# A change to a kernel

A Trainium2 kernel in raw Bass. Each change is traced through the code before it is run; then its result is given, and at the end why.

## The inputs

From the reference program:

~~~python
D_MODEL = 1024
BATCH = 1
SEQ = 512
DEPTH = 2
MEM_LEN = 256
N_MIXERS = 2
N_A = (DEPTH + N_MIXERS - 1) // N_MIXERS
N_B = DEPTH // N_MIXERS
ROPE_THETA = 10000.0
NORM_EPS = 1e-6
DA_HEADS = D_MODEL // 128
DA_QK_DIM = 64
DA_V_DIM = 2 * DA_QK_DIM
DA_Q_BLOCK = 128
DB_PAIRS = ((128, 1), (512, 4), (2048, 16))
DB_SLOTS = 8
DB_HEAD_DIM = 128
DB_Q_BLOCK = 64
XA_HEADS = 4
XA_HEAD_DIM = D_MODEL // XA_HEADS
D_FF = 4 * D_MODEL
kernel_name = 'hybrid_diff_dilated_encoder'
_drawn_inputs = setup_inputs
def setup_inputs(seed: int = 0) -> dict:
    key = jax.random.key(seed)
    ks = jax.random.split(key, 24)
    def gain(k, shape):
        return 1.0 + 0.05 * jax.random.normal(k, shape, jnp.float32)
    def weight(k, shape, fan_in):
        return jax.random.normal(k, shape, jnp.float32) * (fan_in ** -0.5)
    D = D_MODEL
    da_w = DA_HEADS * DA_V_DIM
    db_w = len(DB_PAIRS) * DB_SLOTS * DB_HEAD_DIM
    xa_w = XA_HEADS * XA_HEAD_DIM
    x = jax.random.normal(ks[0], (BATCH, SEQ, D), jnp.float32)
    mem = jax.random.normal(ks[1], (BATCH, MEM_LEN, D), jnp.float32)
    positions = (jnp.arange(SEQ, dtype=jnp.int32)[None, :]
                 + jax.random.randint(ks[2], (BATCH, 1), 0, 1024, dtype=jnp.int32))
    return {
        'x': x,
        'mem': mem,
        'positions': positions,
        'mix_pre_g': gain(ks[3], (DEPTH, D)),
        'mix_post_g': gain(ks[4], (DEPTH, D)),
        'da_w_qkv': weight(ks[5], (N_A, D, 3 * da_w), D),
        'da_lambda': 0.1 * jax.random.normal(ks[6], (N_A, 4, DA_QK_DIM), jnp.float32),
        'da_subln_g': gain(ks[7], (N_A, DA_V_DIM)),
        'da_w_o': weight(ks[8], (N_A, da_w, D), da_w),
        'db_w_qkv': weight(ks[9], (N_B, D, 3 * db_w), D),
        'db_w_o': weight(ks[10], (N_B, DB_SLOTS * DB_HEAD_DIM, D), DB_SLOTS * DB_HEAD_DIM),
        'xa_pre_g': gain(ks[11], (DEPTH, D)),
        'mem_g': gain(ks[12], (DEPTH, D)),
        'xa_wq': weight(ks[13], (DEPTH, D, xa_w), D),
        'xa_wkv': weight(ks[14], (DEPTH, D, 2 * xa_w), D),
        'xa_wo': weight(ks[15], (DEPTH, xa_w, D), xa_w),
        'xa_post_g': gain(ks[16], (DEPTH, D)),
        'ffn_pre_g': gain(ks[17], (DEPTH, D)),
        'w_up': weight(ks[18], (DEPTH, D, D_FF), D),
        'w_down': weight(ks[19], (DEPTH, D_FF, D), D_FF),
        'ffn_post_g': gain(ks[20], (DEPTH, D)),
    }
def setup_inputs(seed=0):
    import zlib
    import numpy as np
    out = dict(_drawn_inputs(seed))
    spreads = {}
    factors = {}
    for name, (base, spread) in spreads.items():
        noise = np.random.default_rng([zlib.crc32(name.encode()), seed]).standard_normal(out[name].shape)
        drawn = base * np.exp(spread * noise) if base else spread * noise
        out[name] = __import__('jax').numpy.asarray(drawn.astype(out[name].dtype))
    for name, factor in factors.items():
        out[name] = (out[name] * factor).astype(out[name].dtype)
    return out
~~~

## The kernel

This version passes the check below. Parts that the changes do not touch are left out, as marked.

~~~python
import math
from contextlib import ExitStack
import numpy as np
import concourse.bass as bass
from concourse import mybir
D = 1024
S = 512
MEM = 256
P = 128
KT = D // P
NB = 512
EPS = 1e-6
# ... lines 13 to 28 left out
    for at, dh in ((0, DA_DQ), (2, DB_DH)):
        inv = np.float32(THETA) ** (-np.arange(0, dh, 2, dtype=np.float32) / np.float32(dh))
        row = np.arange(P) % dh
        cols[:, at] = inv.astype(np.float32)[row % (dh // 2)]
        cols[:, at + 1] = np.where(row < dh // 2, 1.0, -1.0)
    return cols
def two_pi_parts():
    parts, rest = [], 2 * math.pi
    for bits in (8, 9, 9):
        e = math.floor(math.log2(rest)) - bits + 1
        part = math.floor(rest / 2.0**e) * 2.0**e
        parts.append(part)
        rest -= part
    return parts + [rest]
def numbered(names, sizes):
    at, n = {}, 0
    for name, size in zip(names, sizes):
        at[name] = n
        n += size
    return at, n
UNITS, TOTAL_UNITS = numbered(
    ["qkv0", "o0", "kv0", "xq0", "xo0", "ff0", "qkv1a", "qkv1b", "o1", "kv1", "xq1", "xo1", "ff1"],
    [6, 2, 4, 2, 2, 2 * CHUNKS + 2, 3 * GROUPS, 3 * GROUPS, 2, 4, 2, 2, 2 * CHUNKS + 2])
SPLIT_NAMES = ["pre0", "o0", "mem0", "xpre0", "xo0", "fpre0", "ff0", "pre1", "o1", "mem1", "xpre1", "xo1",
               "fpre1", "ff1"]
SPLITS, _ = numbered(SPLIT_NAMES, [KT * CHUNKS if n.startswith("ff") else KT for n in SPLIT_NAMES])
STAGED_NAMES = [n for n in SPLIT_NAMES if n[:2] in ("me", "ff")]
STAGED, _ = numbered(STAGED_NAMES, [KT * CHUNKS if n.startswith("ff") else KT for n in STAGED_NAMES])
STAT_NAMES = ["pre0", "mem0", "mix0", "xpre0", "xa0", "fpre0", "ff0",
              "pre1", "mix1", "xpre1", "xa1", "fpre1", "ff1"]
STATS, _ = numbered(STAT_NAMES, [1] * len(STAT_NAMES))
STAT_BEFORE = {"pre0": UNITS["qkv0"] + 1, "mem0": UNITS["o0"], "ff0": UNITS["qkv1a"], "pre1": UNITS["qkv1a"] + 1, "ff1": TOTAL_UNITS}
for _l in "01":
    STAT_BEFORE.update({"mix" + _l: UNITS["kv" + _l], "xpre" + _l: UNITS["xq" + _l] + 1,
                        "xa" + _l: UNITS["ff" + _l], "fpre" + _l: UNITS["ff" + _l] + 1})
PLAN = [(None, None), (None, None), (0, None), (1, None), (None, 0), (2, None), (None, 1), (3, None), (None, 2),
        (4, None), (None, 3), (5, None), (None, 4), (6, None), (None, 5), (7, None),
        (None, 6), (None, 7), (None, 8)]
FIRST_PLANNED = PLAN.index((0, None))
X_LOADS = [(0, 1), (1, 2)] + [(k, k + 2) for k in range(2, KT, 2)]
FIRST_PAIRS = {0: (0,), 2: (1,), 3: (2,), 4: (3,)}
BOUNDARIES = {"xa0": 0, "ff0": 1, "xa1": 2, "ff1": 3}
HALVED = (0, 1, 2)
HALVES = (slice(0, S // 2), slice(S // 2, S))
FRONT, BACK = HALVES
COLUMN_TILE = 32
WARM_MATMULS = 12
FRONT_PAIRS = {1: 1, 3: 2, 6: 3}
LATE_TILES = range(KT // 2, KT)
PRODUCTS = 7
QUARTER = P * HALF
# ... lines 80 to 87 stand in the diff
INPUT_QUARTERS = ((UPPER, FRONT), (LOWER, FRONT), (LOWER, BACK))
SUM_QUARTERS = ((UPPER, FRONT), (UPPER, BACK), (LOWER, BACK), (LOWER, FRONT))
A11, A21, A22 = range(3)
LINE_PAD = 176
LATE_RESTS = ((), (2, 3), (4, 5), ())
REGION = 9 * KT * 256
T1, T3, T2, T4 = range(4)
SUMMED_BY_DVE = {"xpre0": 7, "fpre0": 6, "pre1": 6, "xpre1": 7, "fpre1": 6}
POOLED = {n: SUMMED_BY_DVE.get(n, 4 if n[:2] in ("xa", "ff") else 1 if n == "pre0" else KT) for n in STAT_NAMES}
def summed(name, k=None):
    before = sum(POOLED[n] - 1 for n in STAT_NAMES[:STATS[name]] if (n in SUMMED_BY_DVE) == (name in SUMMED_BY_DVE))
    return before + (POOLED[name] - 1 if k is None else k)
def stat_bank(name):
    return 4 * (STAT_BEFORE[name] % 2) + 3
def banks_out(u, m, ii=0, nb=4):
    return ii * 4 + (4 * (u // 2) + (m + 1) * (4 // nb))
def by_residue(ap):
    return ap.rearrange("p (r l) -> p r l", r=DIL)
def tile_of(ap, t):
    if t < DIL - 1:
        return by_residue(ap)[:, :, 16 + 32 * t:48 + 32 * t]
    return ap.rearrange("p (r c i) -> p r c i", r=DIL, i=16)[:, :, 0::7, :]
def residue(ap, r):
    return ap.rearrange("p (l r) -> p r l", r=DIL)[:, r]
def build(nc, x, mem, positions, gains, consts, lam, subln_g, da_w_qkv, da_w_o, db_w_qkv, db_w_o,
          xa_wq, xa_wkv, xa_wo, w_up, w_down, out):
    f32, f32r, bf16, i32 = mybir.dt.float32, mybir.dt.float32r, mybir.dt.bfloat16, mybir.dt.int32
    ACT = mybir.ActivationFunctionType
    ALU = mybir.AluOpType
    AX = mybir.AxisListType
    def tiles(w):
        return w.rearrange("(r a p) (n c) -> r n p a c", a=2, p=P, c=NB)
    with ExitStack() as ctx:
        def sb(name, shape, dt=f32, scope=ctx):
            return scope.enter_context(nc.sbuf_tensor(name, shape, dt))
        def sem(name):
            return ctx.enter_context(nc.semaphore(name))
        x_sb = sb("x_sb", [P, KT, S])
        y_sb = sb("y_sb", [P, KT, S])
        with ExitStack() as scope:
            sb("quarter_pad", [P, LINE_PAD], scope=scope)
            quarter_hi = sb("quarter_hi", [P, len(INPUT_QUARTERS), HALF, S // 2], f32r, scope=scope)
        act_hi = sb("act_hi", [P, KT, S], f32r)
        with ExitStack() as scope:
            sb("quarter_pad_lo", [P, LINE_PAD], scope=scope)
            quarter_lo = sb("quarter_lo", [P, len(INPUT_QUARTERS), HALF, S // 2], f32r, scope=scope)
        act_lo = sb("act_lo", [P, KT, S], f32r)
        raw = sb("raw", [P, 4, 2, NB])
        w_hi = sb("w_hi", [P, 4, 2, NB], f32r)
        w_lo = sb("w_lo", [P, 4, 2, NB], f32r)
        with ExitStack() as scope:
# ... lines 139 to 196 left out
        sums_at = ((spare, 0), (spare, QUARTER), (spare, 2 * QUARTER)), ((half_row, 0), (half_row, QUARTER), (spare, 3328))
        def mixed_temp(b, n):
            row, at = sums_at[b % 2][n]
            return row[:, at:at + QUARTER].rearrange("p (t c) -> p t c", t=HALF)
        first_sb = spare[:, 1536:1792]
        joined = spare[:, 1792:2304]
        hidden_sb = spare[:, 2304:3328]
        stage_row = stage[:, :, :].rearrange("p n s -> p (n s)")
        def quarters(j):
            return raw[:, j].rearrange("p a c -> p (a c)").rearrange("p (t c) -> p t c", t=HALF)
        def slot(weights, i):
            flat = weights[:, :, :, :].rearrange("p j a c -> p (j a c)")
            return flat[:, i * QUARTER:(i + 1) * QUARTER].rearrange("p (t c) -> p t c", t=HALF)
        def mixed_source(b, i):
            upper, lower = quarters(2 * (b % 2)), quarters(2 * (b % 2) + 1)
            s2, s1, s4 = [mixed_temp(b, n) for n in range(3)]
            return (upper[:, :, 0:P], s2, s1, upper[:, :, P:2 * P], lower[:, :, 0:P], lower[:, :, P:2 * P], s4)[i]
        def of_block(b, per, at, ii=0):
            return ii * (4 * per) + (per * b + at)
        def first_tile(b):
            n = b // 2 % MIXED_UNITS
            return (n // 2 + 1) * KT + 4 * (n % 2) + 2 * (b % 2)
        raw_loaded = [sem(f"raw_loaded{j}") for j in range(4)]
        w_hi_ready = sem("w_hi_ready")
        w_lo_ready = sem("w_lo_ready")
        pair_used = sem("pair_used")
        bank_done = sem("bank_done")
        bank_out = [sem("bank_out0"), sem("bank_out1")]
        hi_ready = sem("hi_ready")
        lo_ready = sem("lo_ready")
        staged = sem("staged")
        sq_ready = sem("sq_ready")
        sq_summed = sem("sq_summed")
        stat_done = sem("stat_done")
        ln_done = sem("ln_done")
        rstd_ready = sem("rstd_ready")
        y_scaled = sem("y_scaled")
        x_ready = sem("x_ready")
        sq_summed_dve = sem("sq_summed_dve")
        y_cleared = sem("y_cleared")
        front_done = sem("front_done")
        share_front = sem("share_front")
        sq_front = sem("sq_front")
        sq_parts = sem("sq_parts")
        sq_gathered = sem("sq_gathered")
        stat_front = sem("stat_front")
        ln_front = sem("ln_front")
        rstd_front = sem("rstd_front")
        y_front = sem("y_front")
        x_front = sem("x_front")
        hi_front = sem("hi_front")
# ... lines 248 to 253 stand in the diff
        first_read = sem("first_read")
        product_joined = sem("product_joined")
        hidden_relu = sem("hidden_relu")
        folded_base = sem("folded_base")
        folded_hi = sem("folded_hi")
        folded_sum = sem("folded_sum")
        folded_lo = sem("folded_lo")
        rope_done = sem("rope_done")
        sub_sq = sem("sub_sq")
        sub_stat = sem("sub_stat")
        sub_ln = sem("sub_ln")
        sub_rstd = sem("sub_rstd")
        sub_y = sem("sub_y")
        cols_done = sem("cols_done")
        cols_read = sem("cols_read")
        tables_scaled = sem("tables_scaled")
        x_loaded = [sem(f"x_loaded{j}") for j in range(len(X_LOADS))]
        gain_loaded = sem("gain_loaded")
        small_loaded = sem("small_loaded")
        mem_loaded = sem("mem_loaded")
        dve_step = sem("dve_step")
        constants = sem("constants")
        phase_ready = sem("phase_ready")
        mask_step = sem("mask_step")
        angles = sem("angles")
        tables = sem("tables")
        lam_sums = sem("lam_sums")
        lam_exp = sem("lam_exp")
        out_done = sem("out_done")
        class Attention:
            def __init__(self, name, heads, blocks, dilated=False, narrow=False, first_bank=0):
                self.heads, self.steps, self.blocks = heads, S // P, blocks
                self.first_bank, self.turned_bank = first_bank, 4 - first_bank
                self.narrow = narrow
                self.dilated = dilated
                self.copies = 3 if dilated else 1
                self.lag = 3 if narrow else 2
                self.n = heads * self.steps
                self.e, self.p = (el_sb, near_sb) if dilated else (ex_sb, pxT_sb) if narrow else (e_sb, pT_sb)
                self.scores = sem(name + "_scores")
                self.taken = sem(name + "_taken")
                self.exps = sem(name + "_exps")
                self.probs = sem(name + "_probs")
                self.mid = sem(name + "_mid")
                self.mids = 0
                self.turned = sem(name + "_turned")
                self.pT = sem(name + "_pT")
                self.weighed = sem(name + "_weighed")
                self.o_out = sem(name + "_o_out")
            def turn_banks(self, n, b):
                return ps[:, self.turned_bank + n % 2, b * P:(b + 1) * P]
# ... lines 305 to 334 left out
        def _(sp):
            def block_read(b, j, ii):
                sp.wait_ge(mixed_lo, of_block(b, PRODUCTS, (P_T4 if j % 2 else P_T3) + 1, ii))
            def load_mixed(layer, n, ii=0, last_unit=None):
                w = w_up[layer].rearrange("(h t p) (b c) -> h b p t c", t=HALF, p=P, c=2 * P)
                for j in range(4):
                    unit_of = MIXED_UNITS * layer + n
# ... lines 342 to 346 left out
                    sp.dma_start(quarters(j), src[0, 0]).then_inc(mixed_loaded[j], 16)
            def load_unit(u, w, row_pair, col, ii=0, pairs=range(4), mixed=None):
                for j in pairs:
                    if mixed is not None:
                        block_read(2 * mixed + j // 2, j, ii)
                    elif u > 0:
# ... lines 353 to 370 left out
            def after_attention(layer, att):
# ... lines 372 to 390 left out
                mixed = MIXED_UNITS * layer
# ... lines 392 to 397 left out
                load_mixed(layer, MIXED_UNITS - 1)
                u += 2 * CHUNKS
                load_unit(u, down, 4 * (CHUNKS - 1), 0, mixed=mixed + MIXED_UNITS - 1)
# ... lines 401 to 421 left out
        def _(pool):
            sums = 0
            def square_sum(name, k, squares):
# ... lines 425 to 429 left out
                nc.gpsimd.tensor_tensor(squares[:, 0, :], squares[:, 0, :], squares[:, k, :],
                                        ALU.add).then_inc(sq_summed, 1)
# ... lines 432 to 439 left out
            def build_masks():
# ... lines 441 to 464 left out
                    fits(ends[:, 0, :], rows, 15, -1, [[0, P]])
                    fits(ends[:, 1, :], rows, -16, 1, [[0, P]])
                    for t in range(last):
                        part, first = mask[:, t, dil], 16 + 32 * t
                        fits(part, rows, RADIUS - first, -1, [[1, P]])
                        fits(part, rows, RADIUS + first, 1, [[-1, P]])
                    low, high = mask[:, last, dil], mask[:, last, 3 * P:4 * P]
                    fits(low, rows, RADIUS, 1, [[-1, P]])
                    fits(low, rows, 15, -1, [[0, P]], fill=0.0)
                    fits(high, rows, RADIUS - 96, -1, [[1, P]])
                    fits(high, rows, -16, 1, [[0, P]], fill=0.0)
                for t in range(1, last):
                    copied(mask[:, t, 0:2 * P], mask[:, 0, 0:2 * P])
                pool.wait_ge(mask_step, steps)
                nc.gpsimd.tensor_tensor(mask[:, last, dil], mask[:, last, dil], mask[:, last, 3 * P:4 * P],
                                        ALU.add).then_inc(mask_step, 1)
                steps += 1
                pool.wait_ge(phase_ready, 1)
                for t in range(DIL):
                    for a in range(2):
                        far = mask[:, t, 3 * P + a * 64:3 * P + (a + 1) * 64].rearrange("p (a b) -> p a b", b=DIL)
                        copied(far, phase4[:, :].rearrange("p (o b) -> p o b", o=1).broadcast_to([P, 16, DIL]))
                assert steps == MASK_STEPS
            def rope_sum(value, parity, dst, n):
                pool.wait_ge(bank_out[parity], value)
                nc.gpsimd.tensor_tensor(dst, dst, half[:, n % 2:n % 2 + 1, :], ALU.add).then_inc(rope_done, 1)
            def by_token(dst):
                return [(dst, lambda ap: ap)]
            def by_residue(dst):
                return [(dst.rearrange("p o (r l) -> p o l r", r=DIL),
                         lambda ap: ap.rearrange("p o (l r) -> p o l r", r=DIL))]
            def by_tile(dst):
                split = (DIL - 1) * P
                return [(dst[:, :, 0:split].rearrange("p o (t r j) -> p (o t) j r", r=DIL, j=32),
                         lambda ap: ap[:, :, 64:64 + split].rearrange("p o (t j r) -> p (o t) j r", r=DIL, j=32)),
                        (dst[:, :, split:S].rearrange("p o (r c i) -> p (o c) i r", r=DIL, i=16),
                         lambda ap: ap.rearrange("p o (c i r) -> p (o c) i r", i=16, r=DIL)[:, 0::7])]
            def rope_sum_placed(value, parity, dst, n, placed):
                pool.wait_ge(bank_out[parity], value)
                for part, source in placed(dst):
                    last = nc.gpsimd.tensor_tensor(part, source(stage[:, n % 2:n % 2 + 1, :]),
                                                   source(half[:, n % 2:n % 2 + 1, :]), ALU.add)
                last.then_inc(rope_done, 1)
            def mixed_sums(layer, n, ii=0):
                for s in range(2):
                    b = 2 * (MIXED_UNITS * layer + n) + s
                    upper, lower = quarters(2 * s), quarters(2 * s + 1)
                    w11, w21, w12, w22 = upper[:, :, 0:P], upper[:, :, P:2 * P], lower[:, :, 0:P], lower[:, :, P:2 * P]
                    loads = ii * 32 + 16 * (MIXED_UNITS * layer + n + 1)
                    pool.wait_ge(mixed_loaded[2 * s], loads)
                    pool.wait_ge(mixed_loaded[2 * s + 1], loads)
# ... lines 516 to 525 stand in the diff
                u = UNITS["qkv0"] + n // 4
                dst = (q0 if n < 8 else k0)[:, n % 8:n % 8 + 1, :]
                rope_sum(banks_out(u, n % 4), u % 2, dst, n)
            for layer in range(2):
                if layer == 0:
                    for k in range(KT):
                        square_sum("mem0", k, mem_sq)
                for k in range(POOLED[f"mix{layer}"]):
                    square_sum(f"mix{layer}", k, sq)
                if layer == 0:
                    build_masks()
                for k in range(POOLED[f"xa{layer}"]):
                    square_sum(f"xa{layer}", k, sq)
                wait_added(pool, 3 * layer + 1, KT - 1)
                pool.wait_ge(rstd_ready, STATS[f"fpre{layer}"] + 1)
                nc.gpsimd.memset(y_sb[:, :, :], 0.0).then_inc(y_cleared, 1)
                pool.wait_ge(folded_lo, FOLDED * (layer + 1))
                mixed_sums(layer, 0)
                with pool.Fori(0, CHUNKS - 2) as c:
                    for n in (1, 2):
                        mixed_sums(layer, n, c)
                mixed_sums(layer, MIXED_UNITS - 1)
                for k in range(POOLED[f"ff{layer}"]):
                    square_sum(f"ff{layer}", k, sq)
                if layer == 0:
                    for name in ("qkv1a", "qkv1b"):
                        u = UNITS[name]
                        def rope_sums(kind, g, ii):
                            for m in range(HALF):
                                rope_sum_placed(banks_out(u + kind, m, ii), (u + kind) % 2,
                                                (k1 if kind % 2 else q1)[:, g, m, :], m,
                                                (by_tile, by_token, by_tile, by_residue)[kind])
                        for kind in range(2):
                            rope_sums(kind, slice(0, 1), 0)
                        with pool.Fori(0, GROUPS - 1) as g:
                            for kind in range(2, 4):
                                rope_sums(kind, bass.ds(g + 1, 1), g)
        @block.scalar
        def _(act):
            def heads_of(g, ii=0, mixed=None):
                act.wait_ge(raw_loaded[g % 4], ii * 32 + 16 * (g // 4 + 1))
                if mixed is not None:
                    act.wait_ge(product_done, of_block(mixed, PRODUCTS, min(2 * (g % 4) + 2, PRODUCTS), ii))
                elif g >= 4:
                    v, j = divmod(g - 4, 4)
                    if j < 3:
                        act.wait_ge(pair_used, ii * 6 + (3 * v + j + 1))
                    else:
                        act.wait_ge(bank_done, ii * 8 + 4 * (v + 1))
                nc.scalar.activation(w_hi[:, g % 4], raw[:, g % 4], ACT.Copy).then_inc(w_hi_ready, 1)
# ... lines 576 to 581 stand in the diff
                    act.wait_ge(product_done, of_block(b - 1, PRODUCTS, i + 1, ii))
                elif i < PRODUCTS - 1:
                    act.wait_ge(pair_used, ii * 6 + (3 * after_unit + i // 2 + 1))
                else:
                    act.wait_ge(bank_done, ii * 8 + (4 * after_unit + 4))
                nc.scalar.activation(slot(w_hi, i), mixed_source(b, i), ACT.Copy).then_inc(mixed_hi, 1)
            def hidden_squares(b, layer, ii=0):
                n = first_tile(b)
                m, tile = n % KT, ii * KT + n
                first, split = STAGED[f"ff{layer}"], SPLITS[f"ff{layer}"]
                act.wait_ge(product_joined, of_block(b, JOINS, JOINS, ii))
                nc.scalar.activation(hidden_sb[:, S // 2:2 * S], hidden_sb[:, S // 2:2 * S], ACT.Relu).then_inc(hidden_relu, 1)
                act.wait_ge(hidden_relu, of_block(b, 1, 1, ii))
                act.wait_ge(first_read, of_block(b, FIRSTS, FIRSTS, ii))
                act.wait_ge(hi_ready, ii * KT + (split + n))
                act.wait_ge(lo_ready, ii * KT + (split + n))
                nc.scalar.activation(stage_row, hidden_sb, ACT.Square).then_inc(staged, 2)
                act.wait_ge(staged, ii * KT + (first + n + 2))
                nc.scalar.activation(ff_hi[:, m:m + 2, :], stage[:, :, :], ACT.Copy).then_inc(hi_ready, 2)
            def mixed_block(b, layer, ii=0, next_unit=None, follows=True):
                bank = ps[:, 4 * (b % 2), 0:S // 2]
                n = first_tile(b)
                for i in range(PRODUCTS):
                    if i in (P_A11, P_A21):
                        act.wait_ge(product_done, of_block(b, PRODUCTS, i + 1, ii))
                    if i == P_A11:
                        if b > 0:
                            act.wait_ge(product_joined, of_block(b - 1, JOINS, 1, ii))
                        nc.scalar.activation(first_sb, bank, ACT.Copy).then_inc(first_read, 1)
                    if i == P_A21:
                        act.wait_ge(staged, ii * KT + (STAGED[f"ff{layer}"] + n))
                        nc.scalar.activation(hidden_sb[:, 0:S // 2], bank, ACT.Relu).then_inc(first_read, 1)
                    if next_unit is None:
                        mixed_head(b + 1, i, ii)
                    elif i in (1, 3):
                        heads_of(4 * next_unit + i // 2, ii, mixed=b)
                    if i == P_T2 and follows:
                        hidden_squares(b - 1, layer, ii)
                if next_unit is not None:
                    hidden_squares(b, layer, ii)
            def unit(u, bank=None, ii=0, nb=4, between=None, done=2,
                     second=2, tables_of=None, first_steps=None, after=None, next_block=None):
                for j in range(2):
                    if 2 + j >= done:
                        heads_of(4 * u + 2 + j, ii, mixed=after)
                    if between:
                        between(j)
                for m in range(5):
                    if m == 0 and next_block is not None:
                        for i in range(PRODUCTS - 1):
                            mixed_head(next_block, i, ii, after_unit=u)
                    elif m == 0 and u + 1 < TOTAL_UNITS:
# ... lines 634 to 638 left out
                    if m == 4 and next_block is not None:
                        mixed_head(next_block, PRODUCTS - 1, ii, after_unit=u)
# ... lines 641 to 857 left out
            for layer in range(2):
# ... lines 859 to 944 left out
                        act.wait_ge(bank_done, 4 * (u + 1) + 4)
                        act.wait_ge(folded_base, KT * (layer + 1))
                        for n, (rows, cols) in enumerate(INPUT_QUARTERS):
                            nc.scalar.activation(quarter_hi[:, n], sq[:, rows, cols], ACT.Copy).then_inc(folded_hi, 1)
                def folded_sums(j):
                    if j == 1:
                        for n, (rows, cols) in enumerate(SUM_QUARTERS):
                            act.wait_ge(folded_sum, 4 * layer + n + 1)
                            nc.scalar.activation(t_hi[:, n], sq[:, rows, cols], ACT.Copy).then_inc(folded_hi, 1)
                unit(u, first_bank, done=4, second=0)
                unit(u + 1, squares_of(1, 0))
                unit(u + 2, None, between=folded_inputs)
                b = 2 * MIXED_UNITS * layer
                unit(u + 3, None, between=folded_sums, next_block=b)
                mixed_block(b, layer, follows=False)
                mixed_block(b + 1, layer)
                with act.Fori(0, CHUNKS - 2) as c:
                    mixed_block(b + 2, layer, c)
                    mixed_block(b + 3, layer, c, next_unit=u + 4)
                    unit(u + 4, None, c, after=b + 3)
                    unit(u + 5, None, c, next_block=b + 4)
                    mixed_block(b + 4, layer, c, follows=False)
                    mixed_block(b + 5, layer, c)
                b += 2 * MIXED_UNITS - 2
                v = u + 2 * CHUNKS
                mixed_block(b, layer)
                mixed_block(b + 1, layer, next_unit=v)
                unit(v, None, after=b + 1, tables_of=1 if layer == 0 else None)
                v += 1
                for j in range(2):
                    heads_of(4 * v + 2 + j)
                    for k in (2 * j, 2 * j + 1):
                        act.wait_ge(bank_out[(v - 1) % 2], banks_out(v - 1, k))
                        nc.scalar.activation(sq[:, k, :], y_sb[:, k, :], ACT.Square).then_inc(sq_ready, 1)
                def share_square_front(k):
                    act.wait_ge(share_front, 4 * layer + k - 3)
                    nc.scalar.activation(sq[:, k, FRONT], y_sb[:, k, FRONT], ACT.Square).then_inc(sq_front, 1)
                def share_square_back(k):
                    act.wait_ge(bank_out[v % 2], banks_out(v, k - 4))
                    nc.scalar.activation(sq[:, k, BACK], y_sb[:, k, BACK], ACT.Square).then_inc(sq_ready, 1)
                boundary(f"ff{layer}", 2, 1 if layer == 0 else None, "mix_pre_g", v,
                         share_square_front, share_square_back, 3)
        @block.vector
        def _(dve):
            steps = 0
            def step(ins):
                nonlocal steps
                steps += 1
                ins.then_inc(dve_step, 1)
                dve.wait_ge(dve_step, steps)
            def rests_of(g, ii=0):
# ... lines 996 to 1002 stand in the diff
            def hidden_rests(b, layer, ii=0):
                n = first_tile(b)
                m = n % KT
                dve.wait_ge(hi_ready, ii * KT + (SPLITS[f"ff{layer}"] + n + 2))
                nc.vector.tensor_tensor(ff_lo[:, m:m + 2, :], stage[:, :, :], ff_hi[:, m:m + 2, :].bitcast(f32),
                                        ALU.subtract).then_inc(lo_ready, 2)
            def mixed_block(b, layer, ii=0, next_unit=None, follows=True):
                banks = [ps[:, 4 * (b % 2) + n, 0:S // 2] for n in range(4)]
                u2, u3 = joined[:, 0:S // 2], joined[:, S // 2:S]
                for i in range(PRODUCTS):
                    if i == 0:
                        mixed_rest(b, PRODUCTS - 1, ii)
                    if i in (P_T2, P_T3, P_A22):
                        dve.wait_ge(product_done, of_block(b, PRODUCTS, i + 1, ii))
                    if i == P_T2:
                        dve.wait_ge(first_read, of_block(b, FIRSTS, 1, ii))
                        if b > 0:
                            dve.wait_ge(product_joined, of_block(b - 1, JOINS, JOINS, ii))
                        nc.vector.tensor_tensor(u2, first_sb, banks[1], ALU.add).then_inc(product_joined, 1)
                    if i == P_T3:
                        dve.wait_ge(product_joined, of_block(b, JOINS, 1, ii))
                        nc.vector.tensor_tensor(u3, u2, banks[3], ALU.add).then_inc(product_joined, 1)
                        dve.wait_ge(product_joined, of_block(b, JOINS, 2, ii))
                        dve.wait_ge(staged, ii * KT + (STAGED[f"ff{layer}"] + first_tile(b)))
                        nc.vector.tensor_tensor(hidden_sb[:, 3 * S // 2:2 * S], u3, banks[2],
                                                ALU.add).then_inc(product_joined, 1)
                    if i == P_A22:
                        nc.vector.tensor_tensor(hidden_sb[:, S // 2:3 * S // 2].rearrange("p (n s) -> p n s", n=2),
                                                u2.rearrange("p (n s) -> p n s", n=1).broadcast_to([P, 2, S // 2]),
                                                ps[:, 4 * (b % 2) + 2:4 * (b % 2) + 4, 0:S // 2],
                                                ALU.add).then_inc(product_joined, 1)
                    if next_unit is None and i >= 1:
                        mixed_rest(b + 1, i - 1, ii)
                    elif next_unit is not None and i in (2, 4):
                        rests_of(4 * next_unit + i // 2 - 1, ii)
                    if i == P_A21 and follows:
                        hidden_rests(b - 1, layer, ii)
                if next_unit is not None:
                    hidden_rests(b, layer, ii)
            def unit(u, bank=None, ii=0, between=None, done=2, ahead=2, second=2, third=None, first_steps=None, next_block=None):
                for j in range(2):
                    if 2 + j >= done:
                        rests_of(4 * u + 2 + j, ii)
                    if between:
                        between(j)
                for m in range(5):
                    if m == 0 and next_block is not None:
                        for i in range(PRODUCTS - 1):
                            mixed_rest(next_block, i, ii)
                    elif m == 0 and u + 1 < TOTAL_UNITS:
                        rests_of(4 * u + 4, ii)
# ... lines 1054 to 1084 left out
            def rest(name, k, dst_lo, hi, source):
                dve.wait_ge(hi_ready, SPLITS[name] + k + 1)
                nc.vector.tensor_tensor(dst_lo, source, hi.bitcast(f32), ALU.subtract).then_inc(lo_ready, 1)
# ... lines 1088 to 1102 left out
            def post_normed(post, layer, gains_name, i):
# ... lines 1104 to 1116 left out
                nc.vector.tensor_tensor(x_sb[:, i, :], x_sb[:, i, :], y_sb[:, i, :],
                                        ALU.add).then_inc(x_ready, 1)
            def normed_rest(name, layer, gains_name, k, x_new):
                x_new(k)
                dve.wait_ge(hi_ready, SPLITS[name] + k + 1)
                nc.vector.scalar_tensor_tensor(act_lo[:, k, :], x_sb[:, k, :], gcol(layer, gains_name, k),
                                               act_hi[:, k, :].bitcast(f32), ALU.mult,
                                               ALU.subtract).then_inc(lo_ready, 1)
            def square_sum(name, k):
                if 1 <= k < POOLED[name]:
# ... lines 1127 to 1129 left out
                    nc.vector.tensor_tensor(sq[:, 0, :], sq[:, 0, :], sq[:, k, :], ALU.add).then_inc(sq_summed_dve, 1)
# ... lines 1131 to 1136 left out
            def post_normed_front(b, post, layer, gains_name, i):
# ... lines 1138 to 1143 left out
                nc.vector.tensor_tensor(x_sb[:, i, FRONT], x_sb[:, i, FRONT], y_sb[:, i, FRONT],
                                        ALU.add).then_inc(x_front, 1)
            def post_normed_back(post, layer, gains_name, i):
# ... lines 1147 to 1159 left out
                nc.vector.tensor_tensor(x_sb[:, i, BACK], x_sb[:, i, BACK], y_sb[:, i, BACK],
                                        ALU.add).then_inc(x_ready, 1)
            def normed_rest_front(b, layer, gains_name, k):
                dve.wait_ge(hi_front, KT * HALVED.index(b) + k + 1)
                nc.vector.scalar_tensor_tensor(act_lo[:, k, FRONT], x_sb[:, k, FRONT], gcol(layer, gains_name, k),
                                               act_hi[:, k, FRONT].bitcast(f32), ALU.mult,
                                               ALU.subtract).then_inc(lo_front, 1)
            def normed_rest_back(post, name, layer, gains_name, k):
                wait_added(dve, post, k)
                dve.wait_ge(hi_ready, SPLITS[name] + k + 1)
                nc.vector.scalar_tensor_tensor(act_lo[:, k, BACK], x_sb[:, k, BACK], gcol(layer, gains_name, k),
                                               act_hi[:, k, BACK].bitcast(f32), ALU.mult,
                                               ALU.subtract).then_inc(lo_ready, 1)
# ... lines 1173 to 1221 left out
            def whole_turns(layer):
# ... lines 1223 to 1226 left out
                step(nc.vector.tensor_scalar(turns, turns, 12582912.0, None, ALU.add))
                step(nc.vector.tensor_scalar(turns, turns, -12582912.0, None, ALU.add))
            def reduced_angles(layer):
                angle, turns, r, cosine = [(angles_sb if layer else y_sb)[:, n, :] for n in range(4)]
                for part in two_pi_parts():
                    step(nc.vector.scalar_tensor_tensor(angle, turns, -part, angle, ALU.mult, ALU.add))
# ... lines 1233 to 1235 left out
                nc.vector.tensor_scalar(cosine, turns, -1.0, math.pi / 2, ALU.mult, ALU.add).then_inc(angles, 1)
# ... lines 1237 to 1271 left out
            def take_masked(a, t, mid):
# ... lines 1273 to 1275 left out
                nc.vector.tensor_tensor_reduce(
                    out=a.e[:, t % 3, 0:w], in0=ps[:, b:b + 2, :].rearrange("p b c -> p (b c)")[:, 0:w],
                    in1=mask[:, t % DIL, :], scale=-DB_DH ** -0.5, scalar=3.0e38, op0=ALU.add, op1=ALU.min,
# ... lines 1279 to 1284 left out
            def probs_diff(a, t, mid):
# ... lines 1286 to 1290 left out
                nc.vector.scalar_tensor_tensor(e[:, 0:S], e[:, 0:S], s[:, 6:7], e[:, S:2 * S], ALU.mult,
                                               ALU.add).then_inc(a.probs, 1)
# ... lines 1293 to 1309 left out
            def prepare():
# ... lines 1311 to 1317 left out
                for n in range(2):
                    nc.vector.tensor_reduce(lam_w[:, n:n + 1], lam_sb[:, 2 * n, :], AX.X, ALU.add).then_inc(lam_sums, 1)
                dve.wait_ge(constants, 4)
                step(nc.vector.tensor_reduce(phase4[:, :], ident[:, :].rearrange("p (a b) -> p b a", b=DIL), AX.X, ALU.add))
                nc.vector.tensor_scalar(phase4[:, :], phase4[:, :], -MASKED, MASKED, ALU.mult,
                                        ALU.add).then_inc(phase_ready, 1)
# ... lines 1324 to 1332 left out
            step(nc.vector.tensor_tensor(lam_w[:, 4:5], lam_w[:, 3:4], lam_w[:, 2:3], ALU.subtract))
            step(nc.vector.tensor_scalar(lam_w[:, 5:6], lam_w[:, 4:5], -LAMBDA_INIT, None, ALU.add))
# ... lines 1335 to 1356 left out
            for layer in range(2):
# ... lines 1358 to 1448 left out
                def square_rest(n, c):
                    dve.wait_ge(hi_ready, c * KT + (split + n + 1))
                    nc.vector.tensor_tensor(ff_lo[:, n, :], stage[:, n % 2, :], ff_hi[:, n, :].bitcast(f32),
                                            ALU.subtract).then_inc(lo_ready, 1)
                def share_of(u, down, c=0):
                    v = u + down
                    def bank(m):
# ... lines 1456 to 1458 left out
                        nc.vector.tensor_tensor(tile, ps[:, 4 * (v % 2) + m, :], tile,
                                                ALU.add).then_inc(bank_out[v % 2], 1)
# ... lines 1461 to 1470 left out
                def inputs_and_sums(j):
                    if j == 1:
                        for n, (rows, cols) in enumerate(INPUT_QUARTERS):
                            dve.wait_ge(folded_hi, FOLDED * layer + n + 1)
                            nc.vector.tensor_tensor(quarter_lo[:, n], sq[:, rows, cols], quarter_hi[:, n].bitcast(f32),
                                                    ALU.subtract).then_inc(folded_lo, 1)
                        a11, a12, a22, a21 = [sq[:, rows, cols] for rows, cols in SUM_QUARTERS]
                        dve.wait_ge(folded_lo, FOLDED * layer + 3)
                        for n, (dst, left, right) in enumerate(((a11, a12, a11), (a12, a22, a12), (a22, a22, a11), (a21, a21, a22))):
                            dve.wait_ge(folded_sum, 4 * layer + n)
                            nc.vector.tensor_tensor(dst, left, right, ALU.subtract).then_inc(folded_sum, 1)
                def folded_rests(j):
                    if j == 1:
                        for n, (rows, cols) in enumerate(SUM_QUARTERS):
                            dve.wait_ge(folded_hi, FOLDED * layer + 3 + n + 1)
                            nc.vector.tensor_tensor(t_lo[:, n], sq[:, rows, cols], t_hi[:, n].bitcast(f32),
                                                    ALU.subtract).then_inc(folded_lo, 1)
# ... lines 1488 to 1492 left out
                b = 2 * MIXED_UNITS * layer
# ... lines 1494 to 1503 left out
                b += 2 * MIXED_UNITS - 2
# ... lines 1505 to 1511 left out
                def last_share(m, n, out_sem):
                    tile = y_sb[:, 4 + m, HALVES[n]]
                    dve.wait_ge(bank_out[v % 2], banks_out(v - 2, m))
                    nc.vector.tensor_tensor(tile, half_bank(v, m, n), tile, ALU.add).then_inc(out_sem, 1)
# ... lines 1516 to 1526 left out
        def _(pe):
# ... lines 1528 to 1577 left out
            def block_out(b, ii):
                pe.wait_ge(first_read, of_block(b, FIRSTS, FIRSTS, ii))
                pe.wait_ge(product_joined, of_block(b, JOINS, JOINS, ii))
            def mixed_unit(layer, n, ii=0, after_units=None):
                inputs = {P_A11: (quarter_hi[:, A11], quarter_lo[:, A11]), P_T2: (t_hi[:, T2], t_lo[:, T2]),
                          P_T1: (t_hi[:, T1], t_lo[:, T1]), P_T3: (t_hi[:, T3], t_lo[:, T3]),
                          P_A21: (quarter_hi[:, A21], quarter_lo[:, A21]),
                          P_A22: (quarter_hi[:, A22], quarter_lo[:, A22]), P_T4: (t_hi[:, T4], t_lo[:, T4])}
                for s in range(2):
                    b = 2 * (MIXED_UNITS * layer + n) + s
# ... lines 1588 to 1592 left out
                    for i in range(PRODUCTS):
                        pe.wait_ge(mixed_lo, of_block(b, PRODUCTS, i + 1, ii))
                        if i == P_A21:
                            pe.wait_ge(first_read, of_block(b, FIRSTS, 1, ii))
                        if i == P_T4:
                            pe.wait_ge(product_joined, of_block(b, JOINS, 2, ii))
                        if i == P_A22:
                            pe.wait_ge(product_joined, of_block(b, JOINS, 3, ii))
# ... lines 1601 to 1609 left out
            def unit_in_halves(u, hi, lo, split, front=None, before_pair={}, last_bank=None, boundary=None):
                pe.wait_ge(bank_out[u % 2], 4 * (u // 2))
                for n, cols in enumerate(HALVES):
                    for j in range(4):
# ... lines 1614 to 1617 left out
                        for a in range(2):
# ... lines 1619 to 1621 left out
                            elif n == 0 or front is not None:
# ... lines 1623 to 1642 left out
            def statistic(name, squares=sq):
# ... lines 1644 to 1647 left out
                for k in order:
                    if k:
                        pe.wait_ge(sq_ready, KT * STATS[name] + k + 1)
                    elif POOLED[name] > 1:
# ... lines 1652 to 1781 left out
            for layer in range(2):
# ... lines 1783 to 1908 left out
                pe.wait_ge(folded_lo, FOLDED * (layer + 1))
                mixed_unit(layer, 0, after_units=u + 2)
                b = 2 * MIXED_UNITS * layer
# ... lines 1912 to 1916 left out
                mixed_unit(layer, MIXED_UNITS - 1)
                b += 2 * MIXED_UNITS - 2
# ... lines 1919 to 1955 left out
~~~

## The check

Each version is built for the chip and then run in the instruction-level simulator with its race detector on. The run must end, and the outputs must be finite and agree with the reference within bounds. A version can fail by a data race, a semaphore race, a deadlock, NaN or inf, wrong values, a read of memory that it has not written, or a refusal by the build. The simulator fills memory that was never written with NaN and refuses most reads of bytes that still belong to an earlier tile.

## Change 1, to the kernel above

~~~diff
--- before.py
+++ after.py
@@ -80,8 +80,9 @@
 MIXED_UNITS = 2 * (CHUNKS - 1)
 P_A11, P_T2, P_T1, P_T3, P_A21, P_T4, P_A22 = range(PRODUCTS)
 BANK_OF = (0, 1, 2, 3, 0, 3, 2)
-SUMS, FIRSTS, JOINS = 4, 2, 4
-SUM_OF = {P_T2: 2, P_T1: 1, P_T3: 4, P_A22: 3}
+SUMS, PLAIN_SUMS, FIRSTS, JOINS = 2, 2, 2, 4
+SUM_OF = {P_A22: 1, P_T3: 2}
+PLAIN_SUM_OF = {P_T1: 1, P_T2: 2}
 FOLDED = 7
 NEVER = 9
 UPPER, LOWER = slice(0, HALF), slice(HALF, KT)
@@ -248,6 +249,7 @@
         lo_front = sem("lo_front")
         mixed_loaded = [sem(f"mixed_loaded{j}") for j in range(4)]
         mixed_sum = sem("mixed_sum")
+        plain_sum = sem("plain_sum")
         mixed_hi = sem("mixed_hi")
         mixed_lo = sem("mixed_lo")
         product_done = sem("product_done")
@@ -516,10 +518,7 @@
                     s2_sb, s1_sb, s4_sb = [mixed_temp(b, t) for t in range(3)]
                     if b > 1:
                         pool.wait_ge(mixed_lo, of_block(b - 2, PRODUCTS, P_A22 + 1, ii))
-                    nc.gpsimd.tensor_tensor(s1_sb, w21, w22, ALU.add).then_inc(mixed_sum, 1)
-                    pool.wait_ge(mixed_sum, of_block(b, SUMS, 1, ii))
-                    nc.gpsimd.tensor_tensor(s2_sb, s1_sb, w11, ALU.subtract).then_inc(mixed_sum, 1)
-                    pool.wait_ge(mixed_sum, of_block(b, SUMS, 2, ii))
+                    pool.wait_ge(plain_sum, of_block(b, PLAIN_SUMS, PLAIN_SUMS, ii))
                     nc.gpsimd.tensor_tensor(s4_sb, w12, s2_sb, ALU.subtract).then_inc(mixed_sum, 1)
                     nc.gpsimd.tensor_tensor(w21, w11, w21, ALU.subtract).then_inc(mixed_sum, 1)
             for n in range(16):
@@ -576,6 +575,8 @@
             def mixed_head(b, i, ii=0, after_unit=None):
                 if i in SUM_OF:
                     act.wait_ge(mixed_sum, of_block(b, SUMS, SUM_OF[i], ii))
+                elif i in PLAIN_SUM_OF:
+                    act.wait_ge(plain_sum, of_block(b, PLAIN_SUMS, PLAIN_SUM_OF[i], ii))
                 else:
                     act.wait_ge(mixed_loaded[2 * (b % 2) + (i != P_A11)], ii * 32 + 16 * (b // 2 + 1))
                 if after_unit is None:
@@ -996,7 +997,21 @@
                 dve.wait_ge(w_hi_ready, ii * 8 + (g + 1))
                 nc.vector.tensor_tensor(w_lo[:, g % 4], raw[:, g % 4], w_hi[:, g % 4].bitcast(f32),
                                         ALU.subtract).then_inc(w_lo_ready, 1)
+            def plain_sums(b, ii):
+                upper, lower = quarters(2 * (b % 2)), quarters(2 * (b % 2) + 1)
+                s2, s1 = [mixed_temp(b, n) for n in range(2)]
+                if b % (2 * MIXED_UNITS) == 0:
+                    dve.wait_ge(folded_lo, FOLDED * (b // (2 * MIXED_UNITS) + 1))
+                if b > 1:
+                    dve.wait_ge(mixed_lo, of_block(b - 2, PRODUCTS, P_A22 + 1, ii))
+                for j in range(2):
+                    dve.wait_ge(mixed_loaded[2 * (b % 2) + j], ii * 32 + 16 * (b // 2 + 1))
+                nc.vector.tensor_tensor(s1, upper[:, :, P:2 * P], lower[:, :, P:2 * P], ALU.add).then_inc(plain_sum, 1)
+                dve.wait_ge(plain_sum, of_block(b, PLAIN_SUMS, 1, ii))
+                nc.vector.tensor_tensor(s2, s1, upper[:, :, 0:P], ALU.subtract).then_inc(plain_sum, 1)
             def mixed_rest(b, i, ii=0):
+                if i == P_A11:
+                    plain_sums(b, ii)
                 dve.wait_ge(mixed_hi, of_block(b, PRODUCTS, i + 1, ii))
                 nc.vector.tensor_tensor(slot(w_lo, i), mixed_source(b, i), slot(w_hi, i).bitcast(f32),
                                         ALU.subtract).then_inc(mixed_lo, 1)
~~~

### Trace

1. The hunks in order.
 - Constants: `SUMS` falls from 4 to 2, `PLAIN_SUMS` = 2 is new, `SUM_OF` becomes {A22: 1, T3: 2}, and `PLAIN_SUM_OF` = {T1: 1, T2: 2} is new.
 - Semaphores: `plain_sum` is added.
 - Pool `mixed_sums`: s1, s2 and their two waits go. A wait on `plain_sum` comes in, and s4 and the in-place w21 remain.
 - ACT `mixed_head`: T1 and T2 now wait on `plain_sum`.
 - DVE: the new `plain_sums` forms s1 and s2 from raw into `mixed_temp` rows, and `mixed_rest` calls it at `i == P_A11`.

2. Indices. Products run A11=0, T2=1, T1=2, T3=3, A21=4, T4=5, A22=6. `mixed_source` gives w11, s2, s1, the in-place w21, w12, w22, s4. So T2 needs s2, which is the second plain sum (value 2), and T1 needs s1 (value 1). A22 needs s4, Pool's first increment, and T3 needs the in-place result, Pool's second. All four table entries match the order of the increments.

3. Values. `of_block` is `ii * (4 * per) + (per * b + at)`. Blocks 0, 1 and 11 want `plain_sum` 2, 4 and 24, and block 12, first of layer 1, wants 26. In the loop, `mixed_block(b + 5, layer, c)` handles block index 6 at c=1: 8 + 12 + 2 = 22, the target of block 10. `mixed_sum` has the same arithmetic. Loads for index 6 at c=1: 32 + 16·4 = 96 = 16·6, which is unit 5. The Fori advances four blocks a trip, so the factors 4·per and 32 are right.

4. Is each block summed once? `mixed_rest(b, 0)` occurs for `next_block` (`for i in range(PRODUCTS - 1)`) and for b+1 at i = 1 of a `mixed_block` without `next_unit`. The ACT call list covers blocks 0, 1, 2, 3, then b+4 by `next_block`, b+5, the next trip's b+2 by index b+6, and the last two. The DVE call list itself is partly left out (lines 1488 to 1511). Its printed bodies mirror ACT's, and earlier every block needed seven rests, so each had exactly one i = 0.

5. Operands. `quarters(j)` is [128, 4, 256], so the halves are [128, 4, 128], and `mixed_temp` is 512 columns seen as [128, 4, 128]. All operands are in SBUF from partition 0, and their dtype was already used by Pool arithmetic and by the DVE subtraction. The two inputs share a start quadrant, so the Trainium skill's hang on Vector inputs in different quadrants does not arise. No new buffer appears.

6. Same-engine read after write: s2 reads s1 on DVE. The Trainium skill's Vector page says a DRAIN does not make that safe without a semaphore. `dve.wait_ge(plain_sum, of_block(b, PLAIN_SUMS, 1, ii))` stands between. Later DVE reads of s1 and s2 in `mixed_rest` follow `mixed_hi`, and ACT raised that only after `plain_sum`.

7. Could Pool overwrite w21 before DVE has read it? `tensor_tensor(w21, w11, w21, ...)` follows the wait for plain value 2. Value 2 is raised by s2, itself issued after s1's completion was awaited. The same wait gives Pool a finished s2 for s4.

8. Reuse of s1 and s2 rows, block b-2 against b. Their readers are ACT T1/T2, DVE T1/T2, DVE's own s2 subtraction (of s1) and Pool's s4. DVE waits `mixed_lo` at 7·(b-2)+7. That implies `mixed_hi` A22 of b-2, which waited for `mixed_sum` 1 (s4 done). Thus the moved write of s2 is ordered after Pool's read of the old s2.

9. Reuse of raw by DMA. `block_read` waits `mixed_lo` T3+1 for the upper quarter and T4+1 for the lower. T3 depends on `mixed_sum` 2, reached only when both s4 and the in-place sum are complete, and those followed both plain sums. So w11, w21, w12 and w22 have no pending reader from the sums. The exact wait lines 342 to 346 are left out; `block_read` is printed.

10. What went with the removed Pool writes? Pool program order put s1/s2 after `wait_ge(folded_lo, FOLDED * (layer + 1))` and after Pool's earlier operations. DVE repeats the folded wait at b = 0 and b = 12: `MIXED_UNITS` is 6 (four chunks of 1024 make D_FF), so the modulus is 12, and targets are 7 and 14. DVE raises these itself in `folded_rests` at j = 1, before m = 0 of the unit with `next_block`, so it does not wait on its own future. Pool's earlier reads of `half` in the rope sums precede its later square sums in its queue. Those feed the statistics and the normalised inputs that DVE has already consumed. Pool's `memset` of y_sb does not name these temps; the definition of `spare` is left out.

11. Deadlock in the steady state, b to b+1. ACT at i = 1 of block b calls `mixed_head(b + 1, 1)` and now blocks for DVE's s2 of b+1. DVE reaches it at i = 1 of block b after `product_done` T2 of b, `first_read` 1 of b (ACT's i = 0) and earlier joins. `mixed_rest(b, 6)` needs ACT's head 6 of b, issued in the previous block or at m = 4 of the unit. None needs ACT past the blocked place. DVE's `hidden_rests(b - 1)` comes later, at i = 4. PE's T2 of b needs `mixed_lo` 2 of b, already raised.

12. DVE now also waits on the lower quarter's load before its first rest. Where `block_read` gates the load of b+1, it needs `mixed_lo` T4 of b-1, raised in the preceding blocks. At a `next_block`, DVE has finished the unit's rests (`rests_of(4 * u + 2 + j)`) before m = 0, so raw can be released. Could the load wait on something after the blocked DVE point? The printed releases all lie before it.

13. Pool side: it waits for the loads, then `mixed_lo` of b-2, then `plain_sum`. DVE reaches `mixed_rest(b, 3)` only after the sums, and ACT's T3 then waits for Pool. The chain DVE, Pool, ACT, DVE moves forward within the block.

14. Semaphore races. Only DVE raises `plain_sum`, in awaited order, and only Pool raises `mixed_sum`. The next DMA on each `mixed_loaded` follows the consumers' waits through `block_read`. One more name among roughly a hundred or so stays below the 256 on the core, of which some are reserved.

15. Weighing. The arithmetic is the same fp32 work on another engine. The riskiest new access is DVE writing s2 over the row that Pool read for block b-2, closed by `dve.wait_ge(mixed_lo, of_block(b - 2, PRODUCTS, P_A22 + 1, ii))` together with ACT's `mixed_sum` wait for A22. The remaining doubt sits in the left-out load waits and the layout of `spare`. The forecast is a pass.

Verdict before the run: it passes the check (chance of passing: 88 in 100).

### Result

The version passed the check. It also gave the right result on a Trainium2 chip.

## Why change 1 passed

A near version failed with a data race:

~~~text
RaceCondition: Single-core race (core 0)
WRITE(raw) without proper synchronization with prior op READ(raw) which is Pool instruction #121, but this WRITE is only synchronized with Pool instructions through #120. The current op is SDMA packets on HWDGE queue of SP (qSPDynamicHW) engines 0,1,2,3,4,5,6,7,8,9,10,11,12,13,14,15 (#96 on engine 0).
Prior Instruction I-1346 :  PL TensorTensor out=[dt.float32@sq_set+1024:[[4096, 128], [1, 512]]] in=[dt.float32@raw_set+1024:[[4096, 128], [256, 4], [1, 128]], dt.float32@sq_set:[[4096, 128], [1, 512]]] op=AluOpType.subtract  update:S[mixed_sum]++1
[cut]
~~~

From that version to this one:

~~~diff
--- before.py
+++ after.py
@@ -82,5 +82,5 @@
 BANK_OF = (0, 1, 2, 3, 0, 3, 2)
 SUMS, PLAIN_SUMS, FIRSTS, JOINS = 2, 2, 2, 4
-SUM_OF = {P_T3: 1, P_A22: 2}
+SUM_OF = {P_A22: 1, P_T3: 2}
 PLAIN_SUM_OF = {P_T1: 1, P_T2: 2}
 FOLDED = 7
@@ -520,6 +520,6 @@
                         pool.wait_ge(mixed_lo, of_block(b - 2, PRODUCTS, P_A22 + 1, ii))
                     pool.wait_ge(plain_sum, of_block(b, PLAIN_SUMS, PLAIN_SUMS, ii))
+                    nc.gpsimd.tensor_tensor(s4_sb, w12, s2_sb, ALU.subtract).then_inc(mixed_sum, 1)
                     nc.gpsimd.tensor_tensor(w21, w11, w21, ALU.subtract).then_inc(mixed_sum, 1)
-                    nc.gpsimd.tensor_tensor(s4_sb, w12, s2_sb, ALU.subtract).then_inc(mixed_sum, 1)
             for n in range(16):
                 u = UNITS["qkv0"] + n // 4
~~~

The weakest place is reuse of `raw`. The SP's next load of a lower quarter is gated by `block_read`, which waits for `mixed_lo` at `P_T4 + 1`, that is 7b+6 for block b. The product that consumes s4, A22, reaches `mixed_lo` only at 7b+7. So Pool's read of w12 for s4 must be finished by some earlier link. That link is `SUM_OF = {P_A22: 1, P_T3: 2}` with s4 issued first: ACT's T3 head waits for `mixed_sum` 2b+2, a count that needs both Pool subtractions. DVE's rests for T3 and T4 follow it.

The near version issues w21 first, and its T3 waits only for 2b+1. s4 is then awaited only by A22, after the load may start. The message fits: Pool #121 subtracts `sq_set` (s2) from `raw_set+1024`, the first half of quarter 1 (w12 of an even block), and the DMA write is ordered only through #120, likely the w21 subtraction.

The deciding rule, from the code and the message, is that a buffer's release must follow every reader, not only most of them. s1 and s2 are covered because Pool waits for both plain sums first.

The trace in hindsight. The forecast was right. Step 9 decided it: T3 depends on `mixed_sum` 2, "reached only when both s4 and the in-place sum are complete", which is the exact order that the near version lacks. Steps 4, 9 and 10 rested in part on left-out lines (the DVE call list, the load waits, the layout of `spare`), and step 14 estimated the number of semaphores. The passing run settles these doubts for the simulator, and the chip run gave the right result. The message also places s4 and s2 in `sq_set`, which step 10 could not see.

To carry over. When a change moves or renumbers increments on a shared semaphore, list every reader of each buffer and check that the count behind the release that lets a DMA refill it includes each of them, even where the reader's own result is consumed later.
